# One hybrid SSM and sparse-attention decoder layer with feed-forward block

A Trainium2 kernel in Tile, and a series of changes to it. Each change is traced through the code, then its result is given.

The kernel builds a list of `Step` objects, each with its own matmuls, and walks it in order: loads on the sync queue run up to `LOADS` steps ahead, and preparation up to `AHEAD` steps ahead. Preparation splits each float32 weight into a rounded `hi` part on ScalarE and a remainder `lo` on VectorE, and TensorE accumulates hi·hi, lo·hi and hi·lo in PSUM banks from `mmp` and `auxp`. Side work such as the SSM heads, attention and the final merges lives in generators on `aux`, which `tick`, `drain` and `exhaust` advance between steps. Large buffers share numbered slots through `big` and `wide`; the framework orders reads, writes and slot reuse from the order in which the code issues them. The down projection makes two passes over 1024-column halves, sending some row pairs through a seven-product scheme and the rest through plain products, and `finish_tokens` scales and stores the rows.

## The inputs

The reference program's inputs, by name, type and shape:

~~~text
x: float32 [1, 256, 2048]
mix_norm_w: float32 [1, 2048]
w_in: float32 [1, 2048, 10320]
ssm_conv_w: float32 [1, 4, 3072]
ssm_conv_b: float32 [1, 3072]
ssm_dt_bias: float32 [1, 32]
ssm_a_log: float32 [1, 32]
ssm_d: float32 [1, 32]
ssm_norm_w: float32 [1, 2048]
cmp_pos_k: float32 [1, 32, 128]
cmp_w1_k: float32 [1, 4096, 256]
cmp_w2_k: float32 [1, 256, 128]
cmp_pos_v: float32 [1, 32, 128]
cmp_w1_v: float32 [1, 4096, 256]
cmp_w2_v: float32 [1, 256, 128]
attn_norm_w: float32 [1, 2048]
w_out: float32 [1, 4096, 2048]
ffn_norm_w: float32 [1, 2048]
w_up: float32 [1, 2048, 11264]
ffn_conv_w: float32 [1, 3, 11264]
ffn_conv_b: float32 [1, 11264]
w_down: float32 [1, 5632, 2048]
final_norm_w: float32 [2048]
~~~

## The kernel

This version passes the check below. Parts that the changes do not touch are left out, as marked.

~~~python
import math
from collections import deque
from contextlib import ExitStack
import concourse.bass as bass
import concourse.tile as tile
from concourse import mybir
from concourse.masks import make_identity
from concourse._compat import with_exitstack
F32 = mybir.dt.float32
F32R = mybir.dt.float32r
AF = mybir.ActivationFunctionType
ALU = mybir.AluOpType
AX = mybir.AxisListType
P = 128
D = 2048
L = 256
NT = 2
DFF = 5632
NK = D // P
NH = 16
NG = 4
NCMP = 15
NHID = 256
NSH = 32
EPS = 1e-6
AHEAD, LOADS, FIRST_LOADS, WARM = 3, 7, 3, 22
RAWS, SPLITS, LATE = 4, 4, 4
R_SSM = 1.5
RATE = {"b": 2, "c": 2, "dt": 2, "x": 2, "ck": 1, "cv": 1, "q": 1.45, "z": 1.45}
PLAN = "b0 b1 c0 c1 x0 dt x1 x2 x3 x4 x5 x6 x7 kc0 kc1 vc0 vc1 ks0+ks1|ck vs kw0+kw1|cv vw " \
       "q0 q1 q2 q3 z0 z1 q4 q5 z2 z3 q6 q7 z4 z5 z6 z7"
NEG = -1e30
SCALE = 128 ** -0.5
C_Z, C_XS, C_B, C_C, C_DT, C_Q = 0, 2048, 4096, 4608, 5120, 5152
C_KC, C_VC, C_KS, C_VS, C_KW, C_VW, C_GL = 7200, 7712, 8224, 8736, 9248, 9760, 10272
@with_exitstack
def hymba_kernel(
    ctx: ExitStack,
    tc: tile.TileContext,
    x, mix_norm_w, w_in, ssm_conv_w, ssm_conv_b, ssm_dt_bias, ssm_a_log, ssm_d, ssm_norm_w,
    cmp_pos_k, cmp_w1_k, cmp_w2_k, cmp_pos_v, cmp_w1_v, cmp_w2_v, attn_norm_w, w_out,
    ffn_norm_w, w_up, ffn_conv_w, ffn_conv_b, w_down, final_norm_w, out,
):
    nc = tc.nc
    x, out = x[0], out[0]
    w_in, w_out, w_up, w_down = w_in[0], w_out[0], w_up[0], w_down[0]
    const = ctx.enter_context(tc.tile_pool(name="const", bufs=1))
    gp = ctx.enter_context(tc.tile_pool(name="gp", bufs=1))
    stage = ctx.enter_context(tc.tile_pool(name="stage", bufs=3))
    tmp = ctx.enter_context(tc.tile_pool(name="tmp", bufs=2))
    mmp = ctx.enter_context(tc.tile_pool(name="mmp", bufs=4, space=bass.MemoryType.PSUM))
    auxp = ctx.enter_context(tc.tile_pool(name="auxp", bufs=4, space=bass.MemoryType.PSUM))
    dram = ctx.enter_context(tc.tile_pool(name="dram", bufs=1, space=bass.MemoryType.DRAM))
    def big(slot, shape, dtype, name):
        return gp.tile(shape, dtype, tag=f"G{slot}", name=name)
    def wide(slot, shape, dtype, name):
        return gp.tile(shape, dtype, tag=f"H{slot}", name=name)
    def mm_bank():
        return mmp.tile([P, 512], F32, tag="mm", name="mm")
    def aux_bank():
        return auxp.tile([P, 512], F32, tag="aux", name="aux")
    def t256(tag, bufs=2):
        return tmp.tile([P, L], F32, tag=tag, name=tag, bufs=bufs)
    class Pinned:
        def __init__(self, eng):
            self.eng = eng
        def __getattr__(self, name):
            fn = getattr(self.eng, name)
            if not pin:
                return fn
            return lambda *a, **kw: tc.keep_in_program_order(fn(*a, **kw))
    pin = []
    V, A, T = Pinned(nc.vector), Pinned(nc.scalar), nc.tensor
    def split(hi, lo, src):
        A.activation(hi, src, AF.Copy)
        V.tensor_tensor(lo, src, hi.bitcast(F32), op=ALU.subtract)
    def split_scaled(hi, lo, src, col):
        A.activation(hi, src, AF.Copy, scale=col)
        V.scalar_tensor_tensor(lo, src, col, hi.bitcast(F32), op0=ALU.mult, op1=ALU.subtract)
# ... lines 80 to 87 left out
    ident = const.tile([P, P], F32, name="ident")
    make_identity(nc, ident)
    sqrt_set = const.tile([P, 1], F32, name="sqrt_set")
    V.memset(sqrt_set, 1.0)
    eps_t = const.tile([P, 1], F32, name="eps_t")
    V.memset(eps_t, EPS)
    tri = const.tile([P, P], F32, name="tri")
    nc.gpsimd.memset(tri, 1.0)
    nc.gpsimd.affine_select(tri, tri, pattern=[[1, P]], compare_op=ALU.is_ge, fill=0.0, base=0, channel_multiplier=-1)
    t31 = const.tile([P, 1], F32, name="t31")
# ... lines 98 to 100 left out
    for t in range(NT):
        ns = t + 1
        d_ = const.tile([P, 16 + 256 * ns], F32, name=f"dm{t}")
# ... lines 104 to 111 left out
    ones = const.tile([P, 1], F32, name="ones")
    nc.gpsimd.memset(ones, 1.0)
    def load_sqrt(src):
        A.activation(sqrt_set, src, AF.Sqrt)
    load_sqrt(sqrt_set)
    def rsqrt_parts(ssq, n, name, more=None):
        v = const.tile([P, n], F32, name=f"{name}_v")
        r = const.tile([P, n], F32, name=f"{name}_r")
        q = const.tile([P, n], F32, name=f"{name}_q")
        A.activation(r, ssq, AF.Sqrt, bias=eps_t if more is None else more, scale=1.0 / D)
        V.tensor_scalar(v, ssq, 1.0 / D, EPS if more is None else more, op0=ALU.mult, op1=ALU.add)
        V.reciprocal(r, r)
        if n == 1:
            V.scalar_tensor_tensor(q, r, v, r, op0=ALU.mult, op1=ALU.mult)
        else:
            V.tensor_tensor(q, r, r, op=ALU.mult)
            V.tensor_tensor(q, q, v, op=ALU.mult)
        V.tensor_scalar(q, q, -0.5, 1.5, op0=ALU.mult, op1=ALU.add)
        return r, q
    def rsqrt_mean(ssq, n, name):
        r, q = rsqrt_parts(ssq, n, name)
        V.tensor_tensor(r, r, q, op=ALU.mult)
        return r
    hc = [wide(i, [P, 4, 2, L], F32R, f"hcat{i}") for i in range(4)]
    hcat = lambda k: hc[k // 4][:, k % 4]
    mixc = const.tile([P, NK], F32, name="mixc")
    def norm_x():
# ... lines 139 to 145 left out
        for t in range(NT):
            part = const.tile([P, 3], F32, name=f"xsq{t}")
# ... lines 148 to 155 left out
        for t in range(NT):
            tot = const.tile([P, 1], F32, name=f"xss{t}")
# ... lines 158 to 162 left out
    def split_x(ks):
        for k in ks:
            ps = aux_bank()
            c = (k % 8) * P
            for t in range(NT):
                T.transpose(ps[:, t * P:(t + 1) * P], xin[2 * t + k // 8][:, c:c + P], ident)
            split_scaled(hcat(k)[:, 0], hcat(k)[:, 1], ps[:, 0:256], mixc[:, k:k + 1])
    prm = const.tile([P, 584], F32, name="prm")
    O_CW, O_CB, O_SN, O_AN, O_FN, O_PK, O_PV, O_FW, O_FB = 0, 96, 120, 136, 152, 168, 200, 232, 496
    pcol = lambda i: prm[:, i:i + 1]
    dtb = const.tile([NSH, 1], F32, name="dtb")
    nA = const.tile([NSH, 1], F32, name="nA")
    drow = const.tile([P, NSH], F32, name="drow")
    dcol = const.tile([P, NK], F32, name="dcol")
# ... lines 177 to 195 left out
    def make_params():
        o = 0
        for i in range(0, 6, 3):
            ps = aux_bank()
            c = 0
            for pt, n in prow_specs[i:i + 3]:
                T.transpose(ps[:, c:c + n], pt[:n, :], ident[:n, :n])
                c += n
            V.tensor_copy(prm[:, o:o + c], ps[:, :c])
            o += c
        dv = drow.rearrange("p (j e) -> p j e", e=2)
        V.tensor_copy(dcol[0:64], dv[0:64, :, 0])
        V.tensor_copy(dcol[64:128], dv[64:128, :, 1])
# ... lines 209 to 217 left out
    def drain():
        while aux:
            tick(1)
    def exhaust(gen):
        for _ in gen:
            pass
# ... lines 224 to 229 left out
    def interleave(a, b):
        for s_, t_ in zip(a, b):
            steps.extend((s_, t_))
    class Step:
        pass
    def add_chunk(pieces, nk, ncol, mm, post=None, ticks=2, pre=None):
        kh = nk // 2
        for hf in range(2):
            s = Step()
            def load(hf=hf, s=s):
                raw = stage.tile([P, 1024], F32, tag="raw", name="raw", bufs=RAWS)
                s.raw = raw[:, :kh * ncol].rearrange("p (k c) -> p k c", k=kh)
                for dst, src in pieces(s.raw, hf * kh, kh):
                    nc.sync.dma_start(dst, src)
            def prep_hi(s=s):
                hi = stage.tile([P, 1024], F32R, tag="hi", name="whi", bufs=SPLITS)
                hv = hi[:, :kh * ncol].rearrange("p (k c) -> p k c", k=kh)
                A.activation(hv, s.raw, AF.Copy)
                s.w = [hv]
            def prep_lo(s=s):
                lo = stage.tile([P, 1024], F32R, tag="lo", name="wlo", bufs=SPLITS)
# ... lines 251 to 260 left out
            steps.append(s)
    def chan_pair(src, k_of, evac, nk=NK, ticks=2, pre=None):
        st = {}
        for kk in range(0, nk, 8):
            def mm(hf, w, kk=kk):
                hv, lv = w
                if kk == 0 and hf == 0:
                    st["ps"] = [mm_bank(), mm_bank()]
                ks = [(kl, kk + hf * 4 + kl) for kl in range(4)]
                for kl, k in ks:
                    for c in range(2):
                        T.matmul(st["ps"][c], hv[:, kl, c * P:(c + 1) * P], k_of(k), start=(k == 0), stop=False)
                for c in range(2):
                    for kl, k in ks:
                        T.matmul(st["ps"][c][:, 256:512], lv[:, kl, c * P:(c + 1) * P], k_of(k)[:, 0, :],
                                 start=False, stop=(k == nk - 1))
            def post():
                for c in range(2):
                    evac(c, st["ps"][c])
            add_chunk(lambda rv, k0, n, kk=kk: [(rv, src[(kk + k0) * P:(kk + k0 + n) * P, :].rearrange("(k p) c -> p k c", p=P))],
                      8, 256, mm, post if kk + 8 == nk else None, ticks, pre if kk == 0 else None)
    def join(ps, scale=None, out_=None):
        rt = t256("rt")
        u = t256("u") if out_ is None else out_
# ... lines 285 to 290 left out
        return u
    def tok_group(src, nk, act, evac, ticks=2):
        st = {}
        for kk in range(0, nk, 4):
            def mm(hf, w, kk=kk, ts=range(NT)):
                hv, lv = w
                if kk == 0 and hf == 0:
                    st["ps"] = [mm_bank() for _ in range(NT)]
                ks = [(kl, kk + hf * 2 + kl) for kl in range(2)]
                for t in ts:
                    for kl, k in ks:
                        for hl in range(2):
                            T.matmul(st["ps"][t], act(k)[:, hl, t * P:(t + 1) * P], hv[:, kl],
                                     start=(k == 0 and hl == 0), stop=False)
                for t in ts:
                    for kl, k in ks:
                        T.matmul(st["ps"][t], act(k)[:, 0, t * P:(t + 1) * P], lv[:, kl],
                                 start=False, stop=(k == nk - 1))
            def post():
                for t in range(NT):
                    evac(t, st["ps"][t])
            add_chunk(lambda rv, k0, n, kk=kk: [(rv, src[(kk + k0) * P:(kk + k0 + n) * P, :].rearrange("(k p) c -> p k c", p=P))],
                      4, 512, mm, post if kk + 4 >= nk else None, ticks)
        return st
    tokp = const.tile([P, NT, 112], F32, name="tokp")
# ... lines 316 to 318 left out
    acum_d = dram.tile([NSH, L], F32, name="acum_d")
    def dt_softplus(t80):
        dw = big(31, [NSH, 4, L], F32, "dtw")
        xb, m, z2, p_ = (dw[:, i] for i in range(4))
        ow = big(32, [NSH, 2, L], F32, "dtw2")
        e, ones_r = ow[:, 0], ow[:, 1]
        V.memset(ones_r, 1.0)
        A.activation(xb, t80[0:32], AF.Identity, bias=dtb)
        V.tensor_scalar(m, xb, 0.0, None, op0=ALU.max)
        A.activation(e, xb, AF.Abs)
        yield
        A.activation(e, e, AF.Exp, scale=-1.0)
        A.activation(nA, nA, AF.Exp)
        V.tensor_scalar(nA, nA, -1.0, None, op0=ALU.mult)
        V.tensor_scalar(z2, e, 2.0, None, op0=ALU.add)
        V.reciprocal(z2, z2)
        V.tensor_tensor(e, e, z2, op=ALU.mult)
        V.tensor_tensor(z2, e, e, op=ALU.mult)
        V.tensor_scalar(p_, z2, 1.0 / 17, None, op0=ALU.mult)
        yield
        for n in (15, 13, 11):
            V.scalar_tensor_tensor(p_, p_, 1.0 / n, z2, op0=ALU.add, op1=ALU.mult)
        yield
        for n in (9, 7, 5, 3):
            V.scalar_tensor_tensor(p_, p_, 1.0 / n, z2, op0=ALU.add, op1=ALU.mult)
        yield
        V.scalar_tensor_tensor(p_, p_, 1.0, e, op0=ALU.add, op1=ALU.mult)
        V.scalar_tensor_tensor(m, p_, 2.0, m, op0=ALU.mult, op1=ALU.add)
        V.tensor_scalar(xb, m, nA, None, op0=ALU.mult)
        V.tensor_tensor_scan(e, ones_r, xb, 0.0, op0=ALU.mult, op1=ALU.add)
        A.dma_start(acum_d, e)
        yield
        ps = aux_bank()
        for t in range(NT):
            b = t * 144
            sl = slice(t * P, (t + 1) * P)
            T.transpose(ps[:, b:b + 32], m[:, sl], ident[0:32, 0:32])
            T.transpose(ps[:, b + 32:b + 64], e[:, sl], ident[0:32, 0:32])
# ... lines 357 to 379 left out
    def dt_job():
        add_chunk(lambda rv, k0, n: [(rv[:, :, 0:32], w_in[k0 * P:(k0 + n) * P, C_DT:C_DT + 32].rearrange("(k p) c -> p k c", p=P)),
                              (rv[:, :, 32:80], w_in[k0 * P:(k0 + n) * P, C_GL:C_GL + 48].rearrange("(k p) c -> p k c", p=P))],
                  16, 80, dt_mm, dt_post)
# ... lines 384 to 393 left out
    def cb_group(g):
        if g % 2 == 0:
            cbt.append(big(29 + g // 2, [P, 2, 384], F32, f"cbt{g // 2}"))
        for st in range(2):
# ... lines 398 to 407 left out
            yield
    def bc_evac(which, g0):
        def evac(c, ps):
            g = g0 + c
            acc = conv_ssm(ps, 16 + which * 4 + g)
            A.activation(acc, acc, AF.Silu)
            split(bc[g][:, which, 0], bc[g][:, which, 1], acc)
            if which == 1:
                aux.append(cb_group(g))
        return evac
    xs = []
    xdt = []
    def make_xdt(i):
        xd = big(16 + i, [P, NT, 512], F32, f"xdt{i}")
        xdt.append(xd)
        for t in range(NT):
            ps = aux_bank()
            for j in range(4):
                T.transpose(ps[:, j * P:(j + 1) * P], xs[i][:, j, t * P:(t + 1) * P], ident)
            V.tensor_tensor(xd[:, t].rearrange("p (h e) -> p h e", e=64), ps.rearrange("p (h e) -> p h e", e=64),
                            dt_tok(t)[:, 8 * i:8 * i + 8].unsqueeze(2).to_broadcast([P, 8, 64]), op=ALU.mult)
            yield
    acq = {}
    def ssm_heads():
        em = {}
        for j in range(18):
            if j < 16:
                if j % 2 == 0:
                    ac = big(24 + (j // 2) % 2, [P, 4, L], F32, "acq")
                    A.dma_start(ac, acum_d[2 * j:2 * j + 4, :].partition_broadcast(P))
                    acq[j // 2] = ac
                e = big(26 + j % 3, [P, 2, 384], F32, "em")
                em[j] = e
                yield
                for i in range(2):
                    h = 2 * j + i
                    src = acq[j // 2][:, h % 4]
                    V.tensor_scalar(e[:, i, 0:256], src, ac_tok(0)[:, h:h + 1], 0.0, op0=ALU.subtract, op1=ALU.min)
                    V.tensor_scalar(e[:, i, 256:384], src[:, 128:256], ac_tok(1)[:, h:h + 1], 0.0,
                                    op0=ALU.subtract, op1=ALU.min)
                A.activation(e, e, AF.Exp)
            if 1 <= j < 17:
                e = em[j - 1]
                g = (j - 1) // 4
                V.tensor_tensor(e, e, cbt[g // 2][:, g % 2].unsqueeze(1).to_broadcast([P, 2, 384]), op=ALU.mult)
            yield
            if j >= 2:
                jj = j - 2
                e = em.pop(jj)
                ps = aux_bank()
                xd = xdt[jj // 4]
                for i in range(2):
                    cs = slice(((2 * jj + i) % 8) * 64, ((2 * jj + i) % 8) * 64 + 64)
                    po = ps[64 * i:64 * i + 64]
                    T.matmul(po[:, 0:256], xd[:, 0, cs], e[:, i, 0:256], start=True, stop=False)
                    T.matmul(po[:, 128:256], xd[:, 1, cs], e[:, i, 256:384], start=False, stop=True)
                xv = xs[jj // 4][:, jj % 4]
                V.scalar_tensor_tensor(xv, xv, pcol_d(jj), ps[:, 0:256], op0=ALU.mult, op1=ALU.add)
                yield
    ssm_gens = []
    blk_gen, kv_done, cmp_done = [], [], []
    def xs_evac(pr):
        def evac(c, ps):
            i = pr * 2 + c
            acc = conv_ssm(ps, i)
            if i % 4 == 0:
                xs.append(big(8 + i // 4, [P, 4, L], F32, f"xs{i // 4}"))
            A.activation(xs[i // 4][:, i % 4], acc, AF.Silu)
            if i % 4 == 3:
                ssm_gens.append(make_xdt(i // 4))
                aux.append(ssm_gens[-1])
            if i == 15:
                ssm_gens.append(ssm_heads())
                aux.append(ssm_gens[-1])
        return evac
    kcv = [None, None]
    kcat = [None] * NG
    vv = {}
    vcmp = []
    def kc_evac(which, g0):
        def evac(c, ps):
            g = g0 + c
            if g == 0:
                kcv[which] = big(31 + which, [P, NG, L], F32, f"kcv{which}")
            join(ps, out_=kcv[which][:, g])
            if g == 3:
                kv_done.append(which)
                if which == 0 or 0 in cmp_done:
                    queue_blocks(which)
        return evac
    blk = [None] * 4
    def queue_blocks(which):
        blk_gen.append(blocks(which))
        aux.appendleft(blk_gen[which])
    def blocks(which):
        pos = O_PK if which == 0 else O_PV
        kv = kcv[which].rearrange("p g (m b) -> p b g m", b=16)
        for qd in range(4):
            bt = big(12 + qd, [P, 8, 2, 60], F32R, f"blk{which}{qd}")
            blk[qd] = bt
            bf = tmp.tile([P, 512], F32, tag="w512", name="blkf", bufs=1)[:, 0:480].rearrange("p (b r) -> p b r", b=8)
# ... lines 509 to 514 left out
    def kx_evac(b, g0):
        def evac(c, ps):
            g = g0 + c
            if kcat[g] is None:
                kt = big(20 + g, [P, 2, 528], F32R, f"kcat{g}")
                V.memset(kt[:, :, 15:16].bitcast(F32), 0.0)
                kcat[g] = kt
            u = join(ps).rearrange("p (s k) -> p s k", s=2)
            dv_ = [kcat[g][:, hl, 16:528].rearrange("p (s b k) -> p s b k", s=2, b=2)[:, :, b] for hl in range(2)]
            split(dv_[0], dv_[1], u)
        return evac
    def cmp_job(which, w1, ticks):
        st = {}
        w1v = w1[0].rearrange("(o d) c -> d o c", d=P)
        for qd in range(4):
            def mm(hf, w, qd=qd):
                hv, lv = w
                if qd == 0 and hf == 0:
                    st["ps"] = aux_bank()
                for i in range(4):
                    pos = qd * 8 + hf * 4 + i
                    b_ = blk[qd][:, hf * 4 + i]
                    if pos == 0:
                        T.matmul(st["ps"][0:120, 0:256], b_, hv[:, i], start=True, stop=False)
                    T.matmul(st["ps"][0:60, 0:256], b_[:, 0], lv[:, i], start=False, stop=False)
                    if pos > 0:
                        T.matmul(st["ps"][0:120, 0:256], b_, hv[:, i], start=False, stop=(pos == 31))
            def post():
                aux.appendleft(cmp_tail(which, st["ps"]))
                cmp_done.append(which)
                if which == 0 and 1 in kv_done:
                    queue_blocks(1)
            add_chunk(lambda rv, k0, n, qd=qd: [(rv, w1v[:, qd * 8 + k0:qd * 8 + k0 + n, :])], 8, 256, mm,
                      post if qd == 3 else None, ticks, (lambda: exhaust(blk_gen[which])) if qd == 0 else None)
    def thrice(v):
        return v.unsqueeze(2).to_broadcast([P, v.shape[1], 3, NCMP])
    def places(v):
        return v.rearrange("p a (i k) -> p a i k", i=3)[:, :, :, 0:NCMP]
    def cmp_tail(which, ps1):
        w2 = tmp.tile([P, 2, P], F32, tag="w2", name="w2", bufs=1)
        A.dma_start(w2, (cmp_w2_k if which == 0 else cmp_w2_v)[0].rearrange("(j p) c -> p j c", p=P))
        h1 = t256("u")
        A.activation(h1[0:120], ps1[0:120, 0:256], AF.Copy)
        yield
        ps = aux_bank()
        for j in range(2):
            T.transpose(ps[:, j * 120:(j + 1) * 120], h1[0:120, j * P:(j + 1) * P], ident[0:120, 0:120])
        pv = ps[:, 0:240].rearrange("p (j s r) -> p j s r", j=2, s=2)
        rt = t256("rt")[:, 0:120].rearrange("p (j r) -> p j r", j=2)
        if which == 0:
            hg = t256("acc")[:, 0:120].rearrange("p (j r) -> p j r", j=2)
        else:
            hg = big(30, [P, 2, NG, 96], F32, "hgv")
            V.memset(hg, 0.0)
        A.activation(rt, pv[:, :, 1], AF.Copy)
        V.tensor_tensor(rt, pv[:, :, 0], rt, op=ALU.add)
        if which == 0:
            A.activation(hg, rt, AF.Gelu_apprx_tanh)
        else:
            for j in range(2):
                A.activation(places(hg[:, j]), thrice(rt[:, j].rearrange("p (g m) -> p g m", g=NG)),
                             AF.Gelu_apprx_tanh)
        yield
        ps = aux_bank()
        if which == 0:
            for j in range(2):
                T.matmul(ps[:, 0:60], w2[:, j], hg[:, j], start=(j == 0), stop=(j == 1))
            kcmp = t256("u")[:, 0:60]
            V.tensor_copy(kcmp, ps[:, 0:60])
            yield
            for g in range(NG):
                split(kcat[g][:, 0, 0:NCMP], kcat[g][:, 1, 0:NCMP], kcmp[:, g * NCMP:(g + 1) * NCMP])
            yield
        else:
            for g in range(NG):
                for j in range(2):
                    T.matmul(ps[0:96, g * P:(g + 1) * P], hg[:, j, g], w2[:, j],
                             start=(j == 0), stop=(j == 1))
            vt = big(33, [P, 512], F32R, "vcmp")
            A.activation(vt[0:96], ps[0:96], AF.Copy)
            V.tensor_tensor(vt[64:96], ps[64:96], vt[64:96].bitcast(F32), op=ALU.subtract)
            vcmp.append(vt)
            yield
    def v_evac(b):
        def evac(t, ps):
            if b == 0 and t == 0:
                for g_ in ssm_gens:
                    exhaust(g_)
            vt = big(16 + 2 * b + t, [P, 2, 512], F32R, f"v{b}{t}")
            split(vt[:, 0], vt[:, 1], ps)
            vv[b, t] = vt
        return evac
# ... lines 607 to 610 left out
    def attention(g):
# ... lines 612 to 614 left out
        nm = [tmp.tile([P, 4, 3], F32, tag=f"nm{t}", name=f"nm{t}", bufs=1) for t in range(NT)]
        sm = [tmp.tile([P, 4, 3], F32, tag=f"sm{t}", name=f"sm{t}", bufs=1) for t in range(NT)]
# ... lines 617 to 665 left out
        def place_cmp(t):
            pc[t] = tmp.tile([P, 512], F32, tag="w512", name="pc", bufs=1)[:, 0:384].rearrange("p (h k) -> p h k", h=4)
# ... lines 668 to 672 left out
        def trans(t, blk_):
# ... lines 674 to 688 left out
            return r
        def pv(po, t, blk_, r, first, last):
            gs = slice(g * P, (g + 1) * P)
            if blk_ == 0:
# ... lines 693 to 699 left out
        def finish(po, t):
            pov = po.rearrange("p (h q) -> p h q", h=4)
            A.activation(yat[g][:, :, t * P:(t + 1) * P], pov, AF.Copy)
            sq = tmp.tile([P, 512], F32, tag="w512", name="asqt", bufs=1)
# ... lines 704 to 760 left out
        yield
    def q_evac(pr):
        def evac(c, ps):
            if c == 0:
                if pr >= 3:
                    while (pr - 3) // 2 not in scored:
                        tick(1)
                qp[pr] = big(24 + pr % 3, [P, 2, 2, L], F32R, "qp")
            u = join(ps, scale=SCALE)
            split(qp[pr][:, c, 0], qp[pr][:, c, 1], u)
            if pr % 2 == 1 and c == 1:
                aux.append(attention(pr // 2))
        return evac
    ssq = [None]
    def z_evac(pr):
        def evac(c, ps):
            i = pr * 2 + c
            u = join(ps)
            s_ = t256("acc")
            A.activation(s_, u, AF.Silu)
            y = xs[i // 4][:, i % 4]
            V.tensor_tensor(y, y, s_, op=ALU.mult)
            if i == 0:
                ssq[0] = t256("bc1", 1)
                A.activation(ssq[0], y, AF.Square)
            else:
                A.activation(s_, y, AF.Square)
                V.tensor_tensor(ssq[0], ssq[0], s_, op=ALU.add)
# ... lines 789 to 818 left out
    def token_rsqrt(sq, name):
        ps = aux_bank()
        for t in range(NT):
            T.matmul(ps[:, t:t + 1], sq(t), ones[:, 0:1], start=True, stop=True)
        return rsqrt_mean(ps[:, 0:2], 2, name)
# ... lines 824 to 842 left out
    xsq = const.tile([P, NT, 4], F32, name="xsqs")
# ... lines 844 to 855 left out
    def wout_evac(c, part):
        def evac(t, ps):
            sl = x1[c][:, t]
            V.scalar_tensor_tensor(sl, ps, rr[part][:, t:t + 1], sl, op0=ALU.mult, op1=ALU.add)
            if part == "s":
                jk = tmp.tile([P, 512], F32, tag="w512", name="junk", bufs=1)
                A.activation(jk, sl, AF.Square, accum_out=xsq[:, t, c:c + 1])
                if t == 1:
                    aux.append(transpose_x1(c))
                    if c == 3:
                        drain()
                        aux.append(make_r2())
        return evac
    r2bc = [None]
    def make_r2():
        tot = const.tile([P, NT], F32, name="x1ss")
# ... lines 872 to 885 left out
    def start_wout():
        drain()
        aux.append(split_attn())
        drain()
        aux.append(split_ssm())
    steps[n_before].pre = start_wout
    def load_x(c):
        def f():
            x1[c] = big(12 + c, [P, NT, 512], F32, f"x1_{c}")
            for t in range(NT):
                nc.sync.dma_start(x1[c][:, t], x[t * P:(t + 1) * P, c * 512:(c + 1) * 512])
        return f
# ... lines 898 to 904 left out
    def conv_ffn(ps, i, out_):
# ... lines 906 to 908 left out
        for j in range(1, 3):
            V.scalar_tensor_tensor(out_[:, j:], u[:, :L - j], pcol(O_FW + (2 - j) * 88 + i), out_[:, j:],
                                   op0=ALU.mult, op1=ALU.add)
    def gate_evac(pr):
        def evac(c, ps):
            if c == 0:
                drain()
            g_ = t256("gate", 2)
            conv_ffn(ps, pr * 2 + c, g_)
            A.activation(g_, g_, AF.Silu)
            gl_[c] = g_
        return evac
    def val_evac(pr):
        def evac(c, ps):
            k = pr * 2 + c
            acc = t256("acc")
            conv_ffn(ps, 44 + k, acc)
            V.tensor_tensor(acc, acc, gl_[c], op=ALU.mult)
            if c == 0:
                acts[pr] = big(act_slots[pr], [P, 2, 2, L], F32R, f"act{pr}")
            split(acat(k)[:, 0], acat(k)[:, 1], acc)
        return evac
# ... lines 931 to 933 left out
    fsq = const.tile([P, NT, 4], F32, name="fsq")
    fnw = []
    tqs = []
    def load_fnw():
        ft = wide(0, [P, 4, 512], F32, "fnw")
        nc.sync.dma_start(ft.rearrange("p c e -> p (c e)"), final_norm_w.partition_broadcast(P))
        fnw.append(ft)
    def prod_steps(src, np_, pr, act, banks, first, last):
        for kl in range(2):
            k = 2 * pr + kl
            def mm(hf, w, k=k, kl=kl, ids=((0, 0), (0, 1), (1, 0), (1, 1))):
                hv, lv = w
                x_ = banks["x"]
                if not x_:
                    x_.extend(banks["xb"]() for _ in range(4))
                for t, n in ids:
                    for hl in range(2):
                        T.matmul(x_[2 * t + n], act(k)[:, hl, t * P:(t + 1) * P], hv[:, n],
                                 start=(first and kl == 0 and hl == 0), stop=False)
                for t, n in ids:
                    T.matmul(x_[2 * t + n], act(k)[:, 0, t * P:(t + 1) * P], lv[:, n],
                             start=False, stop=(last and kl == 1))
            s = Step()
            def load(k=k, s=s):
                raw = stage.tile([P, 1024], F32, tag="raw", name="raw", bufs=RAWS)
                s.raw = raw.rearrange("p (n c) -> p n c", n=2)
                nc.sync.dma_start(raw, src[k * P:(k + 1) * P, np_ * 1024:(np_ + 1) * 1024])
            s.load = load
            s.prep = halves(s, lambda s=s: s.raw)
            s.mm = lambda s=s, mm=mm: mm(0, s.w)
            s.mm_ids = lambda ids, s=s, mm=mm: mm(0, s.w, ids=ids)
            s.post = s.pre = None
            s.ticks = 2
            steps.append(s)
    def halves(s, src, n=2):
        def prep_hi():
            hi = stage.tile([P, 1024], F32R, tag="hi", name="whi", bufs=SPLITS)
            hv = hi.rearrange("p (n c) -> p n c", n=2)
            A.activation(hv[:, 0:n], src()[:, 0:n], AF.Copy)
            s.w = [hv]
        def prep_lo():
            lo = stage.tile([P, 1024], F32R, tag="lo", name="wlo", bufs=SPLITS)
            lv = lo.rearrange("p (n c) -> p n c", n=2)
            V.tensor_tensor(lv[:, 0:n], src()[:, 0:n], s.w[0].bitcast(F32)[:, 0:n], op=ALU.subtract)
            s.w.append(lv)
        return prep_hi, prep_lo
    def seven_steps(src, np_, pr, parts, banks, first, last):
        st = {}
        def product(bank, a_, w, n, x_first=False):
            (hv, lv), (ah, al) = w, a_()
            kw = dict(start=False, stop=False)
            T.matmul(bank, ah, hv[:, n], start=x_first, stop=False)
            T.matmul(bank, al, hv[:, n], **kw)
            T.matmul(bank, ah, lv[:, n], start=False, stop=last and any(bank is b for b in banks["y"]))
        def y(i):
            if not banks["y"]:
                banks["y"].extend(banks["yb"]() for _ in range(4))
            return banks["y"][i]
        def mm_a(s):
            product(y(0), lambda: parts["a11"], s.w, 0, first)
            product(y(1), lambda: parts["s1"], s.w, 1, first)
        def mm_b(s):
            product(banks["x"][0], lambda: parts["a12"], s.w, 0)
            product(banks["x"][1], lambda: parts["s4"], s.w, 1)
        def mm_c(s):
            product(y(2), lambda: parts["s2"], s.w, 0, first)
            product(y(3), lambda: parts["s3"], s.w, 1, first)
        def mm_d(s):
            product(banks["x"][2], lambda: parts["a22"], s.w, 0)
        def load_row(kl):
            def load():
                raw = stage.tile([P, 1024], F32, tag="raw", name="raw", bufs=RAWS)
                st[kl] = raw.rearrange("p (n c) -> p n c", n=2)
                k = 2 * pr + kl
                nc.sync.dma_start(raw, src[k * P:(k + 1) * P, np_ * 1024:(np_ + 1) * 1024])
            return load
        def t1():
            V.tensor_tensor(st[0][:, 1], st[0][:, 1], st[0][:, 0], op=ALU.subtract)
        def t23():
            q_ = tqs[0][:, 0]
            st["q"] = q_
            V.tensor_tensor(q_[:, 0], st[1][:, 1], st[0][:, 1], op=ALU.subtract)
            V.tensor_tensor(q_[:, 1], q_[:, 0], st[0][:, 0], op=ALU.subtract)
        def t4():
            q_ = tqs[0][:, 1]
            st["r"] = q_
            V.tensor_tensor(q_[:, 0], st[1][:, 0], st["q"][:, 0], op=ALU.subtract)
        def ready():
            while "a22" not in parts:
                tick(1)
        for mm, load, pre, key, n in ((mm_a, load_row(0), t1, 0, 2), (mm_b, load_row(1), None, 1, 2),
                                      (mm_c, None, t23, "q", 2), (mm_d, None, t4, "r", 1)):
            s = Step()
            s.load = load
            hl = halves(s, lambda key=key: st[key], n)
            s.prep = ((pre,) if pre else ()) + hl
            s.mm = lambda s=s, mm=mm: mm(s)
            s.post = None
            s.pre = ready if key == 0 else None
            s.ticks = 0
            steps.append(s)
    def sums(pr, places_, parts):
        at = acts[pr]
        a_ = tmp.tile([P, 512], F32, tag="w512", name="arow", bufs=1).rearrange("p (k t) -> p k t", k=2)
        V.tensor_tensor(a_, at[:, :, 0].bitcast(F32), at[:, :, 1].bitcast(F32), op=ALU.add)
        a11, a21, a12, a22 = a_[:, 0, 0:P], a_[:, 0, P:], a_[:, 1, 0:P], a_[:, 1, P:]
        sv = tqs[0][:, 1, 1].rearrange("p (s t) -> p s t", s=4)
        yield
        V.tensor_tensor(sv[:, 0], a21, a22, op=ALU.add)
        V.tensor_tensor(sv[:, 1], sv[:, 0], a11, op=ALU.subtract)
        V.tensor_tensor(sv[:, 2], a11, a21, op=ALU.subtract)
        V.tensor_tensor(sv[:, 3], a12, sv[:, 1], op=ALU.subtract)
        yield
        spots = places_()
        if len(spots) == 1:
            both = spots[0]
            split(both[:, :, 0], both[:, :, 1], sv)
            spots = [both[:, i] for i in range(4)]
        else:
            spots.append(at[:, 0, :, P:])
            for i in range(4):
                split(spots[i][:, 0], spots[i][:, 1], sv[:, i])
        yield
        for i in range(4):
            parts[f"s{i + 1}"] = spots[i][:, 0], spots[i][:, 1]
        parts["a11"] = at[:, 0, 0, 0:P], at[:, 0, 1, 0:P]
        parts["a12"] = at[:, 1, 0, 0:P], at[:, 1, 1, 0:P]
        parts["a22"] = at[:, 1, 0, P:], at[:, 1, 1, P:]
    SEVEN = list(range(7))
    N_SEVEN = 5, 7
    parts = [{} for _ in SEVEN]
    spots = []
    def make_spots():
        for i in (2, 3):
            h_ = wide(i, [P, 2, 4, 2, P], F32R, f"sums{i}")
            spots.extend([h_[:, j]] for j in range(2))
        ones_ = [tmp.tile([P, 2, P], F32R, tag=tag, name=f"sums_{tag}", bufs=2)
                 for tag in ("rt", "u", "acc", "gate") for _ in range(2)]
        ones_.append(tmp.tile([P, 2, P], F32R, tag="bc1", name="sums_bc1", bufs=1))
        spots.extend(ones_[3 * j:3 * j + 3] for j in range(3))
    def gather(i0, i1):
        if i0 == 0:
            make_spots()
        for i in range(i0, i1):
            yield from sums(SEVEN[i], lambda i=i: spots[i], parts[i])
    def start_down():
        drain()
        tq = wide(1, [P, 2, 2, 512], F32, "tq")
        tqs.append(tq)
        aux.append(gather(0, N_SEVEN[0]))
    def merge(np_, banks):
        y_ = banks["y"]
        c0, c1 = x1[2 * np_], x1[2 * np_ + 1]
        u, v = tqs[0][:, 0, 0], tqs[0][:, 0, 1]
        add = lambda o, a, b: V.tensor_tensor(o, a, b, op=ALU.add)
        A.activation(u, y_[2], AF.Copy)
        add(c0[:, 0], y_[0], c0[:, 0])
        add(u, y_[0], u)
        yield
        add(v, y_[1], u)
        add(c1[:, 0], c1[:, 0], v)
        yield
        add(u, y_[3], u)
        add(c0[:, 1], c0[:, 1], u)
        yield
        add(u, y_[1], u)
        add(c1[:, 1], c1[:, 1], u)
        yield
    def down_evac(c):
        def evac(t, ps):
            sl = x1[c][:, t]
            V.tensor_tensor(sl, ps, sl, op=ALU.add)
            jk = tmp.tile([P, 512], F32, tag="w512", name="junk", bufs=1)
            A.activation(jk, sl, AF.Square, accum_out=fsq[:, t, c:c + 1])
            V.tensor_tensor(sl, sl, fnw[0][:, c], op=ALU.mult)
        return evac
    fpart = const.tile([P, NT], F32, name="fpart")
    def partial_sums(t):
        V.tensor_reduce(fpart[:, t:t + 1], fsq[:, t, 0:3], axis=AX.X, op=ALU.add)
        V.tensor_scalar(fpart[:, t:t + 1], fpart[:, t:t + 1], 1.0 / D, EPS, op0=ALU.mult, op1=ALU.add)
    def finish_tokens(t):
        rf, qf = rsqrt_parts(fsq[:, t, 3:4], 1, f"rf{t}", more=fpart[:, t:t + 1])
        for c in range(4):
            o_ = x1[c][:, t]
            V.tensor_scalar(o_, o_, rf, qf, op0=ALU.mult, op1=ALU.mult)
            (nc.scalar if c % 2 else nc.sync).dma_start(out[t * P:(t + 1) * P, c * 512:(c + 1) * 512], o_)
    orders = ["ppp" + "spp" * 5 + "pppp", "ppp" + "sp" * 3 + "pp" + "sp" * 4 + "ppp"]
    down = []
    n_down = len(steps)
    for np_, order in enumerate(orders):
        banks = {"x": [], "y": [], "xb": aux_bank if np_ == 0 else mm_bank, "yb": mm_bank if np_ == 0 else aux_bank}
        down.append(banks)
        ns = N_SEVEN[np_]
        left = {"p": list(range(ns, 22)), "s": list(range(ns))}
        assert order.count("s") == ns and order.count("p") == 22 - ns
        for i, o in enumerate(order):
            j = left[o].pop(0)
            if o == "p":
                prod_steps(w_down, np_, j, acat, banks, i == 0, i == len(order) - 1)
            else:
                seven_steps(w_down, np_, SEVEN[j], parts[j], banks, j == 0, j == ns - 1)
                if j == ns - 1:
                    steps[-1].post = lambda np_=np_, banks=banks: aux.append(merge(np_, banks))
        if np_ == 0:
            def post0(banks=banks):
                drain()
                for t in range(NT):
                    for n_ in range(2):
                        down_evac(n_)(t, banks["x"][2 * t + n_])
            steps[-1].post = post0
            banks["n"] = len(steps)
    steps[n_down].pre = start_down
    steps[down[0]["n"]].pre = lambda: aux.append(gather(N_SEVEN[0], N_SEVEN[1]))
    steps[n_down + 2].pre = load_fnw
    steps[n_down + 64].pre = lambda: load_sqrt(fsq[:, 0, 0:1])
    last = steps[-LATE:]
    for i, s_ in enumerate(last[:-1]):
        s_.mm = (lambda s_=s_: s_.mm_ids(((0, 0), (0, 1)))) if i < 2 else (lambda s_=s_: s_.mm_ids(((0, 0),)))
    def last_mm():
        drain()
        x_ = down[1]["x"]
        last[-1].mm_ids(((0, 0),))
        down_evac(2)(0, x_[0])
        partial_sums(0)
        for s_ in last[-2:]:
            s_.mm_ids(((0, 1),))
        down_evac(3)(0, x_[1])
        finish_tokens(0)
        for s_ in last:
            s_.mm_ids(((1, 0),))
        down_evac(2)(1, x_[2])
        partial_sums(1)
        for s_ in last:
            s_.mm_ids(((1, 1),))
        down_evac(3)(1, x_[3])
        finish_tokens(1)
    last[-1].mm = last_mm
    n = len(steps)
    li = pi = 0
    def loads_to(i):
        nonlocal li
        while li < n and li <= i:
            if steps[li].load:
                steps[li].load()
            li += 1
    loads_to(FIRST_LOADS)
    load_params()
    norm_x()
    pin.append(1)
    steps[0].prep[0]()
    split_x(range(0, 4))
    steps[0].prep[1]()
    steps[1].prep[0]()
    split_x(range(4, 8))
    steps[1].prep[1]()
    pi = 2
    credit = 0.0
    for i in range(n):
        loads_to(i + LOADS)
        while pi < n and pi <= i + (AHEAD if i > 1 else 2):
            for f_ in steps[pi].prep:
                f_()
            pi += 1
        s = steps[i]
        if s.pre:
            s.pre()
        s.mm()
        if i < 2:
            split_x(range(8 + 4 * i, 12 + 4 * i))
        elif i == 3:
            pin.clear()
            make_params()
        if s.post:
            s.post()
        credit = min(credit + s.ticks, 4.0)
        tick(int(credit))
# ... lines 1210 to 1212 left out
_INS = ['x', 'mix_norm_w', 'w_in', 'ssm_conv_w', 'ssm_conv_b', 'ssm_dt_bias', 'ssm_a_log', 'ssm_d', 'ssm_norm_w',
        'cmp_pos_k', 'cmp_w1_k', 'cmp_w2_k', 'cmp_pos_v', 'cmp_w1_v', 'cmp_w2_v', 'attn_norm_w', 'w_out',
        'ffn_norm_w', 'w_up', 'ffn_conv_w', 'ffn_conv_b', 'w_down', 'final_norm_w']
_OUTS = [((1, 256, 2048), 'float32')]
def kernel(**inputs):
    import numpy as _np
    import concourse.bacc as _bacc
    import concourse.tile as _tile
    from concourse import mybir as _mybir
    from concourse.bass_utils import run_bass_kernel_spmd as _run
    nc = _bacc.Bacc("TRN2", target_bir_lowering=False, num_devices=1)
    arrays, args = {}, []
    for name in _INS:
        a = _np.ascontiguousarray(inputs[name])
        arrays[f"in_{name}_dram"] = a
        args.append(nc.dram_tensor(f"in_{name}_dram", a.shape, _mybir.dt.from_np(a.dtype), kind="ExternalInput").ap())
    for i, (shape, dtype) in enumerate(_OUTS):
        dt = _mybir.dt.from_np(_np.dtype(dtype))
        args.append(nc.dram_tensor(f"out_{i}_dram", shape, dt, kind="ExternalOutput").ap())
# ... lines 1232 to 1237 left out
~~~

## The check

Each version is built for the chip and then run in the instruction-level simulator with its race detector on. The run must end, and the outputs must be finite and agree with the reference within bounds. A version can fail by a data race (a PSUM bank conflict among them), a semaphore race, a deadlock, NaN or inf, wrong values, a read of memory that it has not written, or a refusal by the build. The simulator fills memory that was never written with NaN and refuses most reads of bytes that still belong to an earlier tile. Tile gives a tile its slot at its first write; tiles of one tag take their slots in the order in which the code first writes them, while other ready work may be reordered; a deadlock over slots is found when the kernel is built.

## Change 1, to the kernel above

~~~diff
--- before.py
+++ after.py
@@ -436,7 +436,7 @@
                     ac = big(24 + (j // 2) % 2, [P, 4, L], F32, "acq")
                     A.dma_start(ac, acum_d[2 * j:2 * j + 4, :].partition_broadcast(P))
                     acq[j // 2] = ac
-                e = big(26 + j % 3, [P, 2, 384], F32, "em")
+                e = big((26, 27, 28, 33)[j % 4], [P, 2, 384], F32, "em")
                 em[j] = e
                 yield
                 for i in range(2):
@@ -451,18 +451,18 @@
                 g = (j - 1) // 4
                 V.tensor_tensor(e, e, cbt[g // 2][:, g % 2].unsqueeze(1).to_broadcast([P, 2, 384]), op=ALU.mult)
             yield
-            if j >= 2:
-                jj = j - 2
-                e = em.pop(jj)
-                ps = aux_bank()
-                xd = xdt[jj // 4]
-                for i in range(2):
-                    cs = slice(((2 * jj + i) % 8) * 64, ((2 * jj + i) % 8) * 64 + 64)
-                    po = ps[64 * i:64 * i + 64]
-                    T.matmul(po[:, 0:256], xd[:, 0, cs], e[:, i, 0:256], start=True, stop=False)
-                    T.matmul(po[:, 128:256], xd[:, 1, cs], e[:, i, 256:384], start=False, stop=True)
-                xv = xs[jj // 4][:, jj % 4]
-                V.scalar_tensor_tensor(xv, xv, pcol_d(jj), ps[:, 0:256], op0=ALU.mult, op1=ALU.add)
+            if j >= 3 and j % 2 == 1:
+                ps = {jj: aux_bank() for jj in (j - 3, j - 2)}
+                for jj in ps:
+                    e, xd = em.pop(jj), xdt[jj // 4]
+                    for i in range(2):
+                        cs = slice(((2 * jj + i) % 8) * 64, ((2 * jj + i) % 8) * 64 + 64)
+                        po = ps[jj][64 * i:64 * i + 64]
+                        T.matmul(po[:, 0:256], xd[:, 0, cs], e[:, i, 0:256], start=True, stop=False)
+                        T.matmul(po[:, 128:256], xd[:, 1, cs], e[:, i, 256:384], start=False, stop=True)
+                for jj in ps:
+                    xv = xs[jj // 4][:, jj % 4]
+                    V.scalar_tensor_tensor(xv, xv, pcol_d(jj), ps[jj][:, 0:256], op0=ALU.mult, op1=ALU.add)
                 yield
     ssm_gens = []
     blk_gen, kv_done, cmp_done = [], [], []
~~~

The change rotates the `em` tiles of `ssm_heads` over slots 26, 27, 28 and 33 and issues the PSUM matmuls for two head pairs together on odd `j`. Two things are to be checked: whether every `em` tile is written, multiplied by `cbt` and read before its slot is reused, and whether slot 33 is held by no other live tile, `vcmp` included, while `ssm_heads` runs.

`e = big((26, 27, 28, 33)[j % 4], [P, 2, 384], F32, "em")` gives tile j the slot of tile j-4. Tile j is filled and exponentiated in trip j and multiplied by `cbt` in trip j+1. The matmuls run at odd j from 3 to 17 on tiles j-3 and j-2, multiplied in trips j-2 and j-1; eight such trips cover all 16 tiles. An even j reuses the slot of a tile read in trip j-1, an odd j one read in trip j-2, so every last reader is issued before the next writer. The two `aux_bank()` tiles are filled and read with no `yield` between them, and `auxp` has four slots, one of which a running `cmp_job` may hold.

`vt = big(33, [P, 512], F32R, "vcmp")` stands in the second branch of `cmp_tail`, queued by the `post` of the `cv` job. `PLAN` puts `vs` before `kw0+kw1|cv`, and `v_evac(0)` calls `exhaust(g_)` on every entry of `ssm_gens` at its first evacuation. `ssm_heads` joined that list earlier, at `i == 15`. All `em` reads therefore precede the first write of `vcmp`, which waits only for readers already issued.

Verdict: it passes the check.

Result: the version passed the check.

## Change 2, to the kernel above

~~~diff
--- before.py
+++ after.py
@@ -1044,43 +1044,34 @@
         V.tensor_tensor(sv[:, 2], a11, a21, op=ALU.subtract)
         V.tensor_tensor(sv[:, 3], a12, sv[:, 1], op=ALU.subtract)
         yield
-        spots = places_()
-        if len(spots) == 1:
-            both = spots[0]
-            split(both[:, :, 0], both[:, :, 1], sv)
-            spots = [both[:, i] for i in range(4)]
-        else:
-            spots.append(at[:, 0, :, P:])
-            for i in range(4):
-                split(spots[i][:, 0], spots[i][:, 1], sv[:, i])
-        yield
+        spots = places_() + [at[:, 0, :, P:]]
         for i in range(4):
+            split(spots[i][:, 0], spots[i][:, 1], sv[:, i])
             parts[f"s{i + 1}"] = spots[i][:, 0], spots[i][:, 1]
+            if i % 2:
+                yield
         parts["a11"] = at[:, 0, 0, 0:P], at[:, 0, 1, 0:P]
         parts["a12"] = at[:, 1, 0, 0:P], at[:, 1, 1, 0:P]
         parts["a22"] = at[:, 1, 0, P:], at[:, 1, 1, P:]
-    SEVEN = list(range(7))
-    N_SEVEN = 5, 7
+    SEVEN = list(range(8))
+    spare = []
+    def make_spare():
+        for i in (2, 3):
+            h_ = wide(i, [P, 8, 2, P], F32R, f"sums{i}")
+            spare.extend(h_[:, j] for j in range(8))
+        for tag in ("rt", "u", "acc", "gate"):
+            for _ in range(2):
+                spare.append(tmp.tile([P, 2, P], F32R, tag=tag, name=f"sums_{tag}", bufs=2))
     parts = [{} for _ in SEVEN]
-    spots = []
-    def make_spots():
-        for i in (2, 3):
-            h_ = wide(i, [P, 2, 4, 2, P], F32R, f"sums{i}")
-            spots.extend([h_[:, j]] for j in range(2))
-        ones_ = [tmp.tile([P, 2, P], F32R, tag=tag, name=f"sums_{tag}", bufs=2)
-                 for tag in ("rt", "u", "acc", "gate") for _ in range(2)]
-        ones_.append(tmp.tile([P, 2, P], F32R, tag="bc1", name="sums_bc1", bufs=1))
-        spots.extend(ones_[3 * j:3 * j + 3] for j in range(3))
-    def gather(i0, i1):
-        if i0 == 0:
-            make_spots()
-        for i in range(i0, i1):
-            yield from sums(SEVEN[i], lambda i=i: spots[i], parts[i])
+    def gather():
+        make_spare()
+        for i, pr in enumerate(SEVEN):
+            yield from sums(pr, lambda i=i: spare[3 * i:3 * i + 3], parts[i])
     def start_down():
         drain()
         tq = wide(1, [P, 2, 2, 512], F32, "tq")
         tqs.append(tq)
-        aux.append(gather(0, N_SEVEN[0]))
+        aux.append(gather())
     def merge(np_, banks):
         y_ = banks["y"]
         c0, c1 = x1[2 * np_], x1[2 * np_ + 1]
@@ -1117,22 +1108,21 @@
             o_ = x1[c][:, t]
             V.tensor_scalar(o_, o_, rf, qf, op0=ALU.mult, op1=ALU.mult)
             (nc.scalar if c % 2 else nc.sync).dma_start(out[t * P:(t + 1) * P, c * 512:(c + 1) * 512], o_)
-    orders = ["ppp" + "spp" * 5 + "pppp", "ppp" + "sp" * 3 + "pp" + "sp" * 4 + "ppp"]
+    plain = [pr for pr in range(22) if pr not in SEVEN]
+    orders = ["pppp" + "sp" * 8 + "pp", "pp" + "sp" * 4 + "p" + "sp" * 4 + "ppp"]
     down = []
     n_down = len(steps)
     for np_, order in enumerate(orders):
         banks = {"x": [], "y": [], "xb": aux_bank if np_ == 0 else mm_bank, "yb": mm_bank if np_ == 0 else aux_bank}
         down.append(banks)
-        ns = N_SEVEN[np_]
-        left = {"p": list(range(ns, 22)), "s": list(range(ns))}
-        assert order.count("s") == ns and order.count("p") == 22 - ns
+        left = {"p": list(plain), "s": list(range(len(SEVEN)))}
         for i, o in enumerate(order):
             j = left[o].pop(0)
             if o == "p":
                 prod_steps(w_down, np_, j, acat, banks, i == 0, i == len(order) - 1)
             else:
-                seven_steps(w_down, np_, SEVEN[j], parts[j], banks, j == 0, j == ns - 1)
-                if j == ns - 1:
+                seven_steps(w_down, np_, SEVEN[j], parts[j], banks, j == 0, j == len(SEVEN) - 1)
+                if j == len(SEVEN) - 1:
                     steps[-1].post = lambda np_=np_, banks=banks: aux.append(merge(np_, banks))
         if np_ == 0:
             def post0(banks=banks):
@@ -1141,9 +1131,7 @@
                     for n_ in range(2):
                         down_evac(n_)(t, banks["x"][2 * t + n_])
             steps[-1].post = post0
-            banks["n"] = len(steps)
     steps[n_down].pre = start_down
-    steps[down[0]["n"]].pre = lambda: aux.append(gather(N_SEVEN[0], N_SEVEN[1]))
     steps[n_down + 2].pre = load_fnw
     steps[n_down + 64].pre = lambda: load_sqrt(fsq[:, 0, 0:1])
     last = steps[-LATE:]
~~~

The change runs eight row pairs through `seven_steps` in both column halves, prepares their sums in one `gather` with spots from `spare`, and reorders the steps. Two things are to be checked: whether nothing still needs the part of `at` that the fourth sum overwrites, and whether each `seven_steps` group finds its `parts` complete, given that `steps[n_down + 64].pre` is assigned after the steps are built.

The fourth spot is `at[:, 0, :, P:]`, the hi and lo halves of a21. `sums` first adds hi and lo of the whole pair into the separate tile `a_`, and all four rows of `sv` are formed from `a_` before any `split`. `parts` then names a11, a12, a22 and s1 to s4, never a21. `plain` excludes every pair in `SEVEN`, so `prod_steps` does not read these pairs through `acat` in either pass. The overwritten block has no later reader, and `gather` runs once. `spare` holds 8 + 8 + 8 = 24 views, three for each of the 8 pairs.

Pass 0 has 14 plain pairs and 8 seven-product pairs, 28 + 32 = 60 steps. Each of its eight groups starts with `ready`, which ticks until `"a22"` is in that pair's `parts`, the last entry `sums` sets. All eight are complete before pass 1 begins at offset 60. There `"pp"` takes offsets 60 to 63, so offset 64 opens the first group and the late assignment replaces its `ready`. That group uses `parts[0]`, complete since pass 0. `load_sqrt` reads `fsq` after `post0` wrote it at offset 59.

Verdict: it passes the check.

Result: the version passed the check.

## Change 3, on top of change 2

~~~diff
--- before.py
+++ after.py
@@ -1133,7 +1133,7 @@
             steps[-1].post = post0
     steps[n_down].pre = start_down
     steps[n_down + 2].pre = load_fnw
-    steps[n_down + 64].pre = lambda: load_sqrt(fsq[:, 0, 0:1])
+    steps[n_down + 40].pre = lambda: load_sqrt(fsq[:, 0, 0:1])
     last = steps[-LATE:]
     for i, s_ in enumerate(last[:-1]):
         s_.mm = (lambda s_=s_: s_.mm_ids(((0, 0), (0, 1)))) if i < 2 else (lambda s_=s_: s_.mm_ids(((0, 0),)))
~~~

The change moves the `load_sqrt` call that reads `fsq[:, 0, 0:1]` from the `pre` of step `n_down + 64` to that of step `n_down + 40`. Two things are to be checked: whether the step at `n_down + 40` has no `pre` of its own that must still run, and whether `down_evac` has written `fsq[:, 0, 0:1]` before that step reads it.

In the version it starts from, pass 0 follows `"pppp" + "sp" * 8 + "pp"`. The four plain pairs take offsets 0 to 7, and each `sp` takes four steps plus two, so the groups start at 8, 14, 20, 26, 32, 38, 44 and 50. Offset 40 is the third step of the group at 38, the one with `mm_c` and key `"q"`. `s.pre = ready if key == 0 else None` leaves its `pre` as `None`, so the assignment displaces nothing.

`fsq[:, t, c:c + 1]` is the `accum_out` of the `Square` in `down_evac`. For t = 0 and c = 0 that call comes from `post0`, the `post` of the last step of pass 0. Pass 0 has 28 + 32 = 60 steps, so this is offset 59. The loop issues the `pre` of offset 40 nineteen steps earlier, and an activation issued before the write cannot depend on it. `load_sqrt(fsq[:, 0, 0:1])` thus reads a column of `fsq` that nothing has filled, which the simulator refuses. In the printed lines the value goes only into the scratch column `sqrt_set`.

Verdict: it reads memory that it has not written, or goes out of bounds.

Result: the version read memory that it had not written, or went out of bounds.

~~~text
RuntimeError: Attempt to read data for sbuf tensor fsq_138 (id: 35) accessed memory that's uninitialized
~~~

## Change 4, on top of change 1

~~~diff
--- before.py
+++ after.py
@@ -23,7 +23,7 @@
 NHID = 256
 NSH = 32
 EPS = 1e-6
-AHEAD, LOADS, FIRST_LOADS, WARM = 3, 7, 3, 22
+AHEAD, LOADS, FIRST_LOADS, WARM = 3, 7, 3, 30
 RAWS, SPLITS, LATE = 4, 4, 4
 R_SSM = 1.5
 RATE = {"b": 2, "c": 2, "dt": 2, "x": 2, "ck": 1, "cv": 1, "q": 1.45, "z": 1.45}
@@ -328,7 +328,7 @@
         A.activation(e, xb, AF.Abs)
         yield
         A.activation(e, e, AF.Exp, scale=-1.0)
-        A.activation(nA, nA, AF.Exp)
+        tc.keep_in_program_order(nc.scalar.activation(nA, nA, AF.Exp))
         V.tensor_scalar(nA, nA, -1.0, None, op0=ALU.mult)
         V.tensor_scalar(z2, e, 2.0, None, op0=ALU.add)
         V.reciprocal(z2, z2)
@@ -552,9 +552,10 @@
         return v.rearrange("p a (i k) -> p a i k", i=3)[:, :, :, 0:NCMP]
     def cmp_tail(which, ps1):
         w2 = tmp.tile([P, 2, P], F32, tag="w2", name="w2", bufs=1)
-        A.dma_start(w2, (cmp_w2_k if which == 0 else cmp_w2_v)[0].rearrange("(j p) c -> p j c", p=P))
+        tc.keep_in_program_order(nc.scalar.dma_start(w2, (cmp_w2_k if which == 0 else cmp_w2_v)[0].rearrange("(j p) c -> p j c", p=P)))
         h1 = t256("u")
         A.activation(h1[0:120], ps1[0:120, 0:256], AF.Copy)
+        yield
         yield
         ps = aux_bank()
         for j in range(2):
@@ -574,7 +575,8 @@
             for j in range(2):
                 A.activation(places(hg[:, j]), thrice(rt[:, j].rearrange("p (g m) -> p g m", g=NG)),
                              AF.Gelu_apprx_tanh)
-        yield
+        for _ in range(3):
+            yield
         ps = aux_bank()
         if which == 0:
             for j in range(2):
@@ -962,6 +964,7 @@
             s.prep = halves(s, lambda s=s: s.raw)
             s.mm = lambda s=s, mm=mm: mm(0, s.w)
             s.mm_ids = lambda ids, s=s, mm=mm: mm(0, s.w, ids=ids)
+            s.k = k
             s.post = s.pre = None
             s.ticks = 2
             steps.append(s)
@@ -1099,25 +1102,38 @@
         add(u, y_[1], u)
         add(c1[:, 1], c1[:, 1], u)
         yield
+    def square(t, c, src, col, n=512):
+        jk = tmp.tile([P, 512], F32, tag="w512", name="junk", bufs=1)
+        A.activation(jk[:, 0:n], src, AF.Square, accum_out=col)
     def down_evac(c):
         def evac(t, ps):
             sl = x1[c][:, t]
             V.tensor_tensor(sl, ps, sl, op=ALU.add)
-            jk = tmp.tile([P, 512], F32, tag="w512", name="junk", bufs=1)
-            A.activation(jk, sl, AF.Square, accum_out=fsq[:, t, c:c + 1])
-            V.tensor_tensor(sl, sl, fnw[0][:, c], op=ALU.mult)
+            square(t, c, sl, fsq[:, t, c:c + 1])
+            if c < 2:
+                V.tensor_tensor(sl, sl, fnw[0][:, c], op=ALU.mult)
         return evac
     fpart = const.tile([P, NT], F32, name="fpart")
+    fhalf = const.tile([P, 2], F32, name="fhalf")
     def partial_sums(t):
         V.tensor_reduce(fpart[:, t:t + 1], fsq[:, t, 0:3], axis=AX.X, op=ALU.add)
         V.tensor_scalar(fpart[:, t:t + 1], fpart[:, t:t + 1], 1.0 / D, EPS, op0=ALU.mult, op1=ALU.add)
-    def finish_tokens(t):
-        rf, qf = rsqrt_parts(fsq[:, t, 3:4], 1, f"rf{t}", more=fpart[:, t:t + 1])
-        for c in range(4):
-            o_ = x1[c][:, t]
-            V.tensor_scalar(o_, o_, rf, qf, op0=ALU.mult, op1=ALU.mult)
-            (nc.scalar if c % 2 else nc.sync).dma_start(out[t * P:(t + 1) * P, c * 512:(c + 1) * 512], o_)
-    orders = ["ppp" + "spp" * 5 + "pppp", "ppp" + "sp" * 3 + "pp" + "sp" * 4 + "ppp"]
+    def finish_tokens(t, ssq_, more):
+        v, p_, f = (const.tile([P, 1], F32, name=f"fin{n_}{t}") for n_ in "vpf")
+        r_ = const.tile([P, 1], F32, name=f"finr{t}")
+        A.activation(r_, ssq_, AF.Sqrt, bias=more, scale=1.0 / D)
+        V.tensor_scalar(v, ssq_, 1.0 / D, more, op0=ALU.mult, op1=ALU.add)
+        V.reciprocal(r_, r_)
+        V.scalar_tensor_tensor(p_, r_, v, r_, op0=ALU.mult, op1=ALU.mult)
+        V.scalar_tensor_tensor(f, p_, -3.0, r_, op0=ALU.add, op1=ALU.mult)
+        for q, (c, c0, n) in enumerate(((2, 0, 256), (0, 0, 512), (2, 256, 256), (1, 0, 512), (3, 0, 512))):
+            o_ = x1[c][:, t, c0:c0 + n]
+            if c < 2:
+                A.activation(o_, o_, AF.Copy, scale=f)
+            else:
+                V.scalar_tensor_tensor(o_, o_, f, fnw[0][:, c, c0:c0 + n], op0=ALU.mult, op1=ALU.mult)
+            nc.sync.dma_start(out[t * P:(t + 1) * P, c * 512 + c0:c * 512 + c0 + n], o_)
+    orders = ["ppp" + "spp" * 5 + "pppp", "psp" + "spp" * 5 + "sppp"]
     down = []
     n_down = len(steps)
     for np_, order in enumerate(orders):
@@ -1149,6 +1165,11 @@
     last = steps[-LATE:]
     for i, s_ in enumerate(last[:-1]):
         s_.mm = (lambda s_=s_: s_.mm_ids(((0, 0), (0, 1)))) if i < 2 else (lambda s_=s_: s_.mm_ids(((0, 0),)))
+    def half_of(s_, ps, cols, fresh):
+        hv, lv = s_.w
+        for hl in range(2):
+            T.matmul(ps, acat(s_.k)[:, hl, P:2 * P], hv[:, 1, cols], start=(fresh and hl == 0 and s_ is last[0]), stop=False)
+        T.matmul(ps, acat(s_.k)[:, 0, P:2 * P], lv[:, 1, cols], start=False, stop=s_ is last[-1])
     def last_mm():
         drain()
         x_ = down[1]["x"]
@@ -1158,15 +1179,24 @@
         for s_ in last[-2:]:
             s_.mm_ids(((0, 1),))
         down_evac(3)(0, x_[1])
-        finish_tokens(0)
         for s_ in last:
             s_.mm_ids(((1, 0),))
+        finish_tokens(0, fsq[:, 0, 3:4], fpart[:, 0:1])
         down_evac(2)(1, x_[2])
         partial_sums(1)
+        more_ = down[1]["y"][0]
+        sl = x1[3][:, 1]
         for s_ in last:
-            s_.mm_ids(((1, 1),))
-        down_evac(3)(1, x_[3])
-        finish_tokens(1)
+            half_of(s_, x_[3][:, 0:256], slice(0, 256), False)
+        V.tensor_tensor(sl, x_[3], sl, op=ALU.add)
+        square(1, 3, sl[:, 0:256], fhalf[:, 0:1], 256)
+        more1 = const.tile([P, 1], F32, name="more1")
+        V.scalar_tensor_tensor(more1, fhalf[:, 0:1], 1.0 / D, fpart[:, 1:2], op0=ALU.mult, op1=ALU.add)
+        for s_ in last:
+            half_of(s_, more_[:, 0:256], slice(256, 512), True)
+        V.tensor_tensor(sl[:, 256:512], more_[:, 0:256], sl[:, 256:512], op=ALU.add)
+        square(1, 3, sl[:, 256:512], fhalf[:, 1:2], 256)
+        finish_tokens(1, fhalf[:, 1:2], more1)
     last[-1].mm = last_mm
     n = len(steps)
     li = pi = 0
@@ -1190,7 +1220,7 @@
     credit = 0.0
     for i in range(n):
         loads_to(i + LOADS)
-        while pi < n and pi <= i + (AHEAD if i > 1 else 2):
+        while pi < n and pi <= i + AHEAD and i > 1:
             for f_ in steps[pi].prep:
                 f_()
             pi += 1
@@ -1200,6 +1230,9 @@
         s.mm()
         if i < 2:
             split_x(range(8 + 4 * i, 12 + 4 * i))
+            for f_ in steps[pi].prep:
+                f_()
+            pi += 1
         elif i == 3:
             pin.clear()
             make_params()
~~~

The change reworks the final normalisation, splits the last output block into halves, reorders the second down pass, and adjusts early preparation, pinning and yields. Two things are to be checked: whether `merge` has finished with the bank `down[1]["y"][0]` before `half_of` restarts it as `more_`, and whether `f` in `finish_tokens`, multiplied by `fnw` as loaded, gives the reference's scale.

`merge` is queued by the `post` of the last `s` group. The second order ends in `"sppp"`, so six plain steps follow that group, and `last` covers only the final four. `last_mm` opens with `drain()`, which ticks until `aux` is empty, so all four stages of `merge` are issued before `more_ = down[1]["y"][0]`. `half_of` then sets `start` on the first matmul of `last[0]`; the Trainium skill's page "PSUM — Partial Sum Buffer" says such a matmul clears the bank's written bits and overwrites, so old sums do not enter. This place holds.

In `finish_tokens`, `r_` becomes 1/sqrt(v) and `p_` is r·v·r, about 1. `V.scalar_tensor_tensor(f, p_, -3.0, r_, op0=ALU.add, op1=ALU.mult)` gives (1 - 3)·r, about -2/sqrt(v); the Newton factor needed is (1.5 - 0.5p)·r, which is -0.5 times this. Blocks 0 and 1 take `fnw` in `down_evac` and then `scale=f`; blocks 2 and 3 take both at the end. `load_fnw` brings in `final_norm_w` unscaled, so every output is -2 times the reference.

Verdict: it gives wrong values.

Result: the version gave wrong values.

~~~text
output 0 (1, 256, 2048): relative error 3.000e+00 (under 2e-2 is asked for); farthest at (0, 200, 843): 27.0030460357666 for -13.501516342163086
~~~
